# A change to a kernel

A Trainium2 kernel in raw Bass. Each change is traced through the code before it is run; then its result is given, and at the end why.

## The inputs

From the reference program:

~~~python
D_MODEL = 1024
BATCH = 1
SEQ = 512
DEPTH = 1
D_MIX = D_MODEL
D_ATTN = D_MIX // 2
D_LRU = D_MIX - D_ATTN
HEAD_DIM = 64
N_ATTN_HEADS = D_ATTN // HEAD_DIM
N_LRU_BLOCKS = 8
LRU_BLOCK = D_LRU // N_LRU_BLOCKS
CONV_WIDTH = 4
LRU_C = 8.0
Q_BLOCK = 128
N_GROUPS = 4
EXPERTS_PER_GROUP = 4
N_EXPERTS = N_GROUPS * EXPERTS_PER_GROUP
TOP_K_IN_GROUP = 2
D_EXPERT = D_MODEL // 2
LN_EPS = 1e-5
RMS_EPS = 1e-6
NEG_INF = -1e30
DEEPNORM_ALPHA = (2.0 * DEPTH) ** 0.25
DEEPNORM_BETA = (8.0 * DEPTH) ** -0.25
D_IN = 3 * D_ATTN + N_ATTN_HEADS + 2 * D_LRU
_first_inputs = first_inputs
_narrow_inputs = first_inputs
GRID_W = 64
CTX_LEN = 256
NA_HEADS = 8
NA_WIN_R = 8
NA_WIN_C = 16
GQA_HEADS = 8
GQA_KV_HEADS = 2
ROPE_THETA = 10000.0
N_EXPERTS_2 = 32
TOP_K = 4
D_FF = D_MODEL
SWIGLU_LIMIT = 7.0
SWIGLU_ALPHA = 1.702
EXPERT_BLOCK = 128
NORM_EPS = 1e-6
NA_WIDTH = NA_HEADS * HEAD_DIM
GQA_WIDTH = GQA_HEADS * HEAD_DIM
GQA_KV_WIDTH = GQA_KV_HEADS * HEAD_DIM
def setup_inputs(seed=0):
    out = dict(first_inputs(seed))
    for name, value in second_inputs(seed + 1).items():
        if name != "x":
            out[name + "_2"] = value
    return out
def setup_inputs(seed=0):
    import zlib
    import numpy as np
    out = dict(_drawn_inputs(seed))
    spreads = {}
    factors = {'ctx_2': 6.953,
     'c_ctx_2': 2.818,
     'b_mod_2': 8.0,
     'g_pre_mix_2': 8.0,
     'g_post_mix_2': 8.0,
     'g_pre_ffn_2': 8.0,
     'g_post_ffn_2': 28.038,
     'rpb_2': 51.382,
     'g_qnorm_2': 8.0,
     'g_knorm_2': 8.0,
     'b_router_2': 47.466,
     'b_gu_2': 43.319,
     'b_dn_2': 64.0}
    for name, (base, spread) in spreads.items():
        noise = np.random.default_rng([zlib.crc32(name.encode()), seed]).standard_normal(out[name].shape)
        drawn = base * np.exp(spread * noise) if base else spread * noise
        out[name] = __import__('jax').numpy.asarray(drawn.astype(out[name].dtype))
    for name, factor in factors.items():
        out[name] = (out[name] * factor).astype(out[name].dtype)
    return out
~~~

## The kernel

This version passes the check below. Parts that the changes do not touch are left out, as marked.

~~~python
from collections import namedtuple
from contextlib import ExitStack, contextmanager
import concourse.bass as bass
from concourse import mybir
F32 = mybir.dt.float32
F32R = mybir.dt.float32r
I32 = mybir.dt.int32
U32 = mybir.dt.uint32
ALU = mybir.AluOpType
ACT = mybir.ActivationFunctionType
AX = mybir.AxisListType
P = 128
D = 1024
KD = D // P
T = 512
TT = T // P
CTX = 256
TC = CTX // P
HD = 64
NH = 8
DA = 512
ALPHA = 2.0 ** 0.25
NEG = -1e30
SLOTS = 6
# ... lines 25 to 41 left out
    before = nc.snapshot_sems()
# ... lines 43 to 50 left out
def stream_sems(nc, ctx, prefix, used=None, after=None, offset=0):
    s = Parts()
    s.hi_made = nc.alloc_semaphore(name=f"{prefix}_hi_made")
    s.lo_made = nc.alloc_semaphore(name=f"{prefix}_lo_made")
    s.chunk_used = used if used is not None else nc.alloc_semaphore(name=(f"{prefix}_chunk_used"))
    s.after, s.offset = after, offset
    s.landed = [nc.alloc_semaphore(name=(f"{prefix}_landed{i}")) for i in range(SLOTS)]
    return s
def used_by(s, c, per=0, j=0):
    return s.after[c] if s.after is not None else per * j + (c + 1 + s.offset)
def load_chunk(sp, k, s, src, c, per=0, j=0):
    if per or c >= SLOTS:
        sp.wait_ge(s.chunk_used, used_by(s, c - SLOTS, per, j))
    dst = k.ring[:, c % SLOTS, :]
    if len(src.shape) == 3:
        dst = dst.rearrange("p (a b) -> p a b", a=src.shape[1])
# ... lines 67 to 79 stand in the diff
def chunk_halves(pe, k, s, c, width, per=0, j=0):
    pe.wait_ge(s.lo_made, per * j + c + 1)
    hi = k.hi_ring[:, c % HI_SLOTS, :].rearrange("p (a b) -> p a b", b=width)
    lo = k.ring_lo[:, c % SLOTS, :].rearrange("p (a b) -> p a b", b=width)
    return hi, lo
NBIAS = 6 * KD
# ... lines 86 to 170 left out
class Modulation:
    def __init__(self, nc, ctx, name, jobs, acc, psum, turns=1):
        self.jobs, self.acc, self.psum, self.turns = jobs, acc, psum, turns
        self.s = sems(nc, ctx, name, "used", "acc", "summed", "put", "stored", "chain")
        self.landed = [nc.alloc_semaphore(name=f"{name}_landed{i}") for i in range(SLOTS)]
# ... lines 176 to 182 left out
        self.per = -(-len(self.steps) // turns)
# ... lines 184 to 186 left out
    def load(self, k, sp):
        for n, ((_, piece), w, _) in enumerate(self.pieces):
            for q in range(NQ):
                c = n * NQ + q
                if c >= SLOTS:
                    sp.wait_ge(self.s.used, c - SLOTS + 1)
                src = w[0, q * 256:(q + 1) * 256, piece * D:(piece + 1) * D]
                sp.dma_start(k.ring[:, c % SLOTS, :].rearrange("p (k n) -> p k n", k=2),
                             src.rearrange("(k p) n -> p k n", p=P)).then_inc(self.landed[c % SLOTS], 16)
    def accumulate(self, k, dve, u):
        for n, q, kk, i in self.steps[u * self.per:(u + 1) * self.per]:
            c, group, acc = n * NQ + q, self.pieces[n][2], self.acc[i % NACC]
            dve.wait_ge(self.landed[c % SLOTS], 16 * (c // SLOTS + 1))
            chunk = k.ring[:, c % SLOTS, :].rearrange("p (k n) -> p k n", k=2)[:, kk, :]
            cond = self.jobs[i][3]
            scale = k.silu[:, KD * cond + 2 * q + kk:KD * cond + 2 * q + kk + 1]
# ... lines 203 to 210 left out
            if kk == 1 and i == group[-1]:
                dve.wait_ge(self.s.acc, self.steps.index((n, q, kk, i)) + 1)
                dve.sem_inc(self.s.used, 1)
# ... lines 214 to 225 left out
    def put(self, k, dve, jobs):
        for i in jobs:
            _, block, piece, _, kind, target, gain, _ = self.jobs[i]
            at = block * NBIAS + piece * KD
            bias, psum = k.bias_cols[:, at:at + KD], self.psum[i % 2]
            dve.wait_ge(self.s.summed, i + 1)
            if kind == "plain":
                dve.tensor_tensor(target, psum, bias, ALU.add).then_inc(self.s.put, 1)
                continue
            ins = dve.scalar_tensor_tensor(out=target, in0=psum, scalar=1.0, in1=bias, op0=ALU.add, op1=ALU.add)
            if kind == "gain":
                ins.then_inc(self.s.chain, 1)
                dve.wait_ge(self.s.chain, sum(job[4] == "gain" for job in self.jobs[:i + 1]))
# ... lines 239 to 266 left out
def normalise(nc, k, name, src, ntt, width, dst, centre, eps, gain=None, bias=None, store=None):
    halves = width // 512
    with stage(nc) as ctx:
# ... lines 270 to 278 left out
        def _(sp):
            if gain is not None:
                sp.dma_start(gain_t, gain.partition_broadcast(P)).then_inc(s.rows, 16)
            if bias is not None:
                sp.dma_start(bias_t, bias.partition_broadcast(P)).then_inc(s.rows, 16)
# ... lines 284 to 289 left out
        def _(dve):
# ... lines 291 to 306 left out
            if gain is not None:
                dve.wait_ge(s.rows, 16 * (1 + (bias is not None)))
# ... lines 309 to 325 left out
def turn(nc, k, name, src, ntt, nk, scale, shift, hi, lo, plain=None):
    n = ntt * P
    with stage(nc) as ctx:
        s = sems(nc, ctx, name, "turned", "whole", "hi", "lo")
        whole = k.pair[:, :, 0:n]
        block = ctx.enter_context(nc.Block())
        @block.tensor
        def _(pe):
            for i in range(nk):
                if i >= 2:
                    pe.wait_ge(s.whole, i - 1)
                for t in range(ntt):
                    ins = pe.transpose(k.psum[:, i % 2, t * P:(t + 1) * P], src[:, t, i * P:(i + 1) * P], k.ident[:])
                ins.then_inc(s.turned, 1)
        @block.scalar
        def _(act):
            for i in range(nk):
                act.wait_ge(s.turned, i + 1)
                if plain is None and i >= 2:
                    act.wait_ge(s.lo, i - 1)
                out = plain[:, i, :] if plain is not None else whole[:, i % 2, :]
                bias = shift[:, i:i + 1] if shift is not None else 0.0
                if shift is not None:
                    ins = act.activation(out, k.psum[:, i % 2, 0:n], ACT.Identity, bias=bias, scale=scale[:, i:i + 1])
                elif scale is not None:
                    ins = act.activation(out, k.psum[:, i % 2, 0:n], ACT.Identity, scale=scale[:, i:i + 1])
                else:
                    ins = act.activation(out, k.psum[:, i % 2, 0:n], ACT.Copy)
                ins.then_inc(s.whole, 1)
                if plain is None:
                    act.wait_ge(s.whole, i + 1)
                    act.activation(hi[:, i, :], whole[:, i % 2, :], ACT.Copy).then_inc(s.hi, 1)
        @block.vector
        def _(dve):
            if plain is None:
                for i in range(nk):
                    dve.wait_ge(s.hi, i + 1)
                    dve.tensor_tensor(lo[:, i, :], whole[:, i % 2, :], hi[:, i, :].bitcast(F32),
                                      ALU.subtract).then_inc(s.lo, 1)
def project(nc, k, name, chunks, on_dve=False, rows=None, loads=()):
# ... lines 366 to 371 left out
    after = [sum(o[0] <= n for o in outs) for n in range(len(chunks))]
    stores = [m for m, (_, use, _) in enumerate(outs) if "store" in use]
    with stage(nc) as ctx:
        s = sems(nc, ctx, name, "multiplied", "emptied", "chain", "rows")
        stored = [nc.alloc_semaphore(name=f"{name}_stored{i}") for i in range(4)] if stores else []
        ss = stream_sems(nc, ctx, name, used=s.multiplied, after=after)
# ... lines 378 to 447 left out
def column_chunk(w, first, width=256):
# ... lines 449 to 460 left out
def forget_gates(nc, k, a, u, z, cum, t1, t2, t3, t4):
    first = 3 * DA
    with stage(nc) as ctx:
        s = sems(nc, ctx, "fg", "loaded", "split", "multiplied", "biased", "exp", "chain", "done")
# ... lines 465 to 481 left out
        def _(act):
            act.wait_ge(s.multiplied, 1)
            act.wait_ge(s.loaded, 32)
            act.activation(z, k.psum[0:NH, 0, :], ACT.Identity, bias=b_f).then_inc(s.biased, 1)
            act.wait_ge(s.biased, 1)
            act.wait_ge(s.biased, 2)
            act.activation(t1, t1, ACT.Exp, scale=-1.0).then_inc(s.exp, 1)
        @block.vector
        def _(dve):
# ... lines 491 to 494 left out
            dve.tensor_tensor(w_lo, w, w_hi.bitcast(F32), ALU.subtract).then_inc(s.split, 1)
            dve.wait_ge(s.biased, 1)
            dve.scalar_tensor_tensor(out=t1, in0=z, scalar=-1.0, in1=z, op0=ALU.mult,
                                     op1=ALU.max).then_inc(s.biased, 1)
# ... lines 499 to 504 left out
def rg_lru(nc, k, a, xb, gb, xc, r, ig, gl, out):
    NJ = DA // P
    HW = HD
    with stage(nc) as ctx:
# ... lines 509 to 580 left out
        def _(act):
            act.wait_ge(s.lam, 1)
            act.activation(e, e, ACT.Exp, scale=-1.0).then_inc(s.lam_exp, 1)
            for i, (t, b, j) in enumerate((t, b, j) for t, b in ((r, "b_rg"), (ig, "b_ig")) for j in range(NJ)):
                act.wait_ge(s.gates, i + 1)
                act.activation(t[:, j, :], k.psum[:, i, :], ACT.Sigmoid, bias=col(k, b, j)).then_inc(s.gated, 1)
            act.wait_ge(s.cubic, 1)
            act.activation(flat(gl), flat(gl), ACT.Tanh, scale=0.7978845608028654).then_inc(s.tanh, 1)
# ... lines 589 to 591 left out
            for j in range(NJ):
                act.activation(xc[:, j, :], r[:, j, :], ACT.Tanh, scale=rate[:, j:j + 1]).then_inc(s.tanh_a, 1)
            act.wait_ge(s.tanh_a, NJ)
            for j in range(NJ):
                act.activation(r[:, j, :], r[:, j, :], ACT.Exp, scale=rate[:, j:j + 1]).then_inc(s.tanh_a, 1)
            act.wait_ge(s.variance, 1)
            act.activation(flat(xc), flat(gb), ACT.Sqrt).then_inc(s.root, 1)
def attention(nc, k, name, units, probs, turned, beside=None):
# ... lines 600 to 602 left out
    with stage(nc) as ctx:
# ... lines 604 to 657 left out
        def _(dve):
            link = chain(dve, s.chain)
            def find_max(u):
                dve.wait_ge(s.scored, u + 1)
                if units[u]["bias"] is not None:
                    bias = units[u]["bias"]
# ... lines 664 to 669 left out
            def scale(u):
# ... lines 671 to 690 left out
        def _(act):
            def exp(u):
# ... lines 693 to 698 left out
                act.activation(probs[:, u % 2, 0:n], logits[:, u % 2, 0:n], ACT.Exp,
                               bias=neg_max[:, u % 2:u % 2 + 1],
                               accum_out=total[:, u % 4:u % 4 + 1]).then_inc(s.exp_done, 1)
            def read_turned(u):
                if u >= 2:
                    act.wait_ge(s.mixed, u - 1)
                for i, (g0, g1) in enumerate(groups[u]):
                    m = upto[u] - len(groups[u]) + i
                    act.wait_ge(s.turned, m + 1)
                    act.activation(turned[:, u % 2, g0:g1, :].rearrange("p g n -> p (g n)"),
                                   k.psum[:, 4 + m % 2, 0:(g1 - g0) * P], ACT.Copy).then_inc(s.turned_read, 1)
# ... lines 710 to 714 left out
def norm_branches(nc, k, name, branches, squares):
    NJ = DA // P
    with stage(nc) as ctx:
        s = sems(nc, ctx, name, "squared", "summed", "chain", "mean", "root", "whole", "hi")
        block = ctx.enter_context(nc.Block())
        @block.vector
        def _(dve):
            link = chain(dve, s.chain)
            flat = lambda t: t.rearrange("p j n -> p (j n)")
            for b, (whole, _, _, _) in enumerate(branches):
                dve.tensor_tensor(flat(squares[b]), flat(whole), flat(whole), ALU.mult).then_inc(s.squared, 1)
# ... lines 726 to 729 left out
            for b, (whole, gain, _, _) in enumerate(branches):
# ... lines 731 to 733 left out
                for j in range(NJ):
                    dve.scalar_tensor_tensor(out=whole[:, j, :], in0=whole[:, j, :], scalar=col(k, gain, j),
                                             in1=rstd, op0=ALU.mult, op1=ALU.mult).then_inc(s.whole, 1)
# ... lines 737 to 747 left out
        def _(act):
# ... lines 749 to 751 left out
            for b, (whole, _, hi, _) in enumerate(branches):
                act.wait_ge(s.whole, NJ * (b + 1))
                act.activation(hi.rearrange("p j n -> p (j n)"), whole.rearrange("p j n -> p (j n)"),
                               ACT.Copy).then_inc(s.hi, 1)
def split_tiles(nc, k, name, tiles):
    with stage(nc) as ctx:
# ... lines 758 to 761 left out
        def _(act):
            for whole, hi, _ in tiles:
                act.activation(flat(hi), flat(whole), ACT.Copy).then_inc(s.hi, 1)
# ... lines 765 to 769 left out
def block_one_mixer(nc, k, a):
    w_1, w_2 = a["w_ada"], a["w_mod_2"]
    g_mix, g_ffn = col(k, "g_mix", 0, KD), col(k, "g_ffn", 0, KD)
    mod, gate = k.mod, k.gate_rows
# ... lines 774 to 790 left out
    def area(first, n, cols, dtype=F32):
        t = (k.arena if dtype is F32 else k.arena_r)[:, first:first + n * cols]
        return t.rearrange("p (a b) -> p a b", a=n)
    xn = area(0, TT, D)
# ... lines 795 to 811 left out
    for first, kind, put in ((gate0, "F", lambda h: put_f(xb, 2 * h, 3)), (gate0 + DA, "F", lambda h: put_f(gb, 2 * h)),
                             (0, "F", lambda h: put_f(q, 2 * h, scale=HD ** -0.5)), (DA, "F", lambda h: put_f(kf, 2 * h)),
                             (2 * DA, "T", lambda h: put_t(v, 256 * h))):
# ... lines 815 to 823 left out
    for h in range(NH):
        rows, j = slice(HD * (h % 2), HD * (h % 2) + HD), h // 2
        for t in range(TT):
            n = (t + 1) * P
            units.append(dict(
# ... lines 829 to 831 left out
                bias=None, n=n, v=[v[:, g, h * HD:(h + 1) * HD] for g in range(t + 1)],
# ... lines 833 to 857 left out
def route(nc, k, name, u, routers, experts, top, groups):
    E, G = experts, groups
    W = E + G
    R = k.route
    NI = R.max_items + 1
    with stage(nc) as ctx:
# ... lines 864 to 877 left out
        w, bias, logits = take(KD, W), take(W), take(TT, W)
        scores, hits, cand = take(TT, E), take(TT, E), take(TT, E)
        best, first, chosen = take(TT, top), take(TT), take(top, TT, E)
# ... lines 881 to 891 left out
        def _(sp):
            c = 0
            for ws, bs in routers:
# ... lines 895 to 897 left out
                sp.dma_start(bias[:, c:c + n], bs.partition_broadcast(P)).then_inc(s.loaded, 16)
# ... lines 899 to 928 left out
        def _(dve):
# ... lines 930 to 941 left out
            if G:
                glog = logits[:, :, 0:G]
                first_max(glog, G, g_best, g_hits, g_cand, g_hot)
                dve.tensor_tensor(g_shift, glog, wide(g_best, 2, G), ALU.subtract).then_inc(s.gexp_in, 1)
# ... lines 946 to 966 left out
            dve.sem_inc(s.chosen, 1)
            dve.tensor_tensor(shifted, best, wide(best[:, :, 0], 2, top), ALU.subtract).then_inc(s.wexp_in, 1)
# ... lines 969 to 981 left out
            link(dve.tensor_tensor(start, upto, blocks, ALU.subtract))
# ... lines 983 to 989 left out
            link(dve.tensor_scalar(upto[:, E - 1:E], upto[:, E - 1:E], 1.0, None, ALU.subtract))
# ... lines 991 to 1010 left out
            listed = k.psum[:, 3, 0:NI]
            link(dve.tensor_scalar(dest, listed, 0.0, None, ALU.is_equal))
            link(dve.tensor_scalar(dest, dest, k.token[:, 0:1], None, ALU.mult))
            link(dve.tensor_tensor(dest, dest, listed, ALU.add))
            link(dve.tensor_scalar(empty, listed, 0.0, float(top * T + 1), ALU.is_equal, ALU.mult))
# ... lines 1016 to 1028 stand in the diff
    def area(first, n, cols, dtype=F32):
# ... lines 1030 to 1036 stand in the diff
    h_hi, h_lo = area(9216, FK, P, F32R), area(10240, FK, P, F32R)
    ysb = area(11264, 2, 512)
    bias_hl = k.arena_r[0:64, 12288:15360]
    bias_raw = k.arena[0:64, 15360:18432]
    sel_up = [k.arena_r[0:64, 18432 + P * p:18432 + P * (p + 1)] for p in range(2)]
    sel_down = k.arena_r[0:64, 18432 + 2 * P:18432 + 3 * P]
    idx = k.arena[:, 18432 + 3 * P:18433 + 3 * P].bitcast(I32)
    to_row = k.arena[:, 18433 + 3 * P:18434 + 3 * P].bitcast(I32)
    UP, YB, TB = 0, 4, 6
    with stage(nc) as ctx:
        s = sems(nc, ctx, name, "idx", "to_row", "settled", "gathered", "x_turned", "x_whole", "x_hi", "x_lo", "clipped", "part_read",
                 "line_done", "sig", "h_part", "h_turned", "h_hi", "h_lo", "y_put", "y_stored", "y_free", "bias", "bias_hi",
                 "bias_lo", "sel_up", "sel_down")
        ss = stream_sems(nc, ctx, name, offset=SLOTS)
# ... lines 1051 to 1055 left out
        def _(sp):
            if biased:
                for half in range(2):
                    c = 0
                    for b in m.bias:
                        sp.dma_start(bias_raw[32 * half:32 * half + b.shape[0], c:c + b.shape[1]], b).then_inc(s.bias, 16)
                        c += b.shape[1]
            def up(e, groups, c0, per, j):
                for c, g, kh in chunks(j, groups, c0):
                    _, w, first, _ = groups[g]
                    src = w[bass.ds(e, 1), kh * 512:(kh + 1) * 512, first:first + 512]
                    load_chunk(sp, k, ss, src.rearrange("a (k p) n -> p (a k) n", p=P), c, per, j)
            def down(e, c0, per, j):
                for q in range(nB):
                    src = m.down[bass.ds(e, 1), q * 256:(q + 1) * 256, :]
                    load_chunk(sp, k, ss, src.rearrange("a (k p) n -> p (a k) n", p=P), c0 + q, per, j)
            def expert(j):
                return sp.value_load(R.expert_i[0:1, bass.ds(j, 1)], min_val=0, max_val=m.experts - 1)
# ... lines 1074 to 1077 left out
            with sp.Fori(0, PAIRS) as i:
                for p in (1, 2):
                    j = 2 * i + p
                    with sp.If(j < n):
                        e = expert(j)
                        up(e, A, -nB, PER, j)
                        down(expert(j - 1), nA - nB, PER, j)
                        up(e, C, nA, PER, j)
            down(expert(n - 1), -nB, PER, n)
        @block.gpsimd
        def _(pool):
            n = pool.value_load(R.last[0:1, 0:1], min_val=0, max_val=R.max_items - 1) + 1
            def gather(j, first=False):
                if not first:
# ... lines 1092 to 1094 left out
                if not first:
                    pool.wait_ge(s.x_turned, j)
                pool.sem_inc(s.settled, 1)
                pool.indirect_dma_start(xg, None, m.x, bass.IndirectOffsetOnAxis(ap=idx.bitcast(U32), axis=0)
                                        ).then_inc(s.gathered, 16)
            def scatter(j):
# ... lines 1101 to 1103 left out
                pool.sem_inc(s.settled, 1)
# ... lines 1105 to 1107 left out
                pool.sem_inc(s.y_free, 1)
            pool.sem_inc(s.y_put, 1)
            pool.sem_inc(s.y_free, 1)
# ... lines 1111 to 1120 left out
        def _(pe):
            n = pe.value_load(R.last[0:1, 0:1], min_val=0, max_val=R.max_items - 1) + 1
            def turn_x(j, first=False):
                pe.wait_ge(s.gathered, 16 * j + 16)
                if not first:
                    pe.wait_ge(s.h_lo, j - 1)
                    pe.wait_ge(s.x_whole, j)
                for kk in range(KD):
                    ins = pe.transpose(k.psum[:, TB + kk // 4, (kk % 4) * P:(kk % 4 + 1) * P],
                                       xg[:, kk * P:(kk + 1) * P], k.ident[:])
                ins.then_inc(s.x_turned, 1)
            def turn_h(j):
                pe.wait_ge(s.h_part, len(A) * j + len(A))
                pe.wait_ge(s.x_whole, j + 2)
                for kk in range(FK):
                    ins = pe.transpose(k.psum[:, TB + kk // 4, (kk % 4) * P:(kk % 4 + 1) * P],
                                       h[:, kk * P:(kk + 1) * P], k.ident[:])
                ins.then_inc(s.h_turned, 1)
            def up(p, groups, c0, per, j, before=None):
                for c, g, kh in chunks(j, groups, c0):
                    if before is not None and c - c0 == HT_BEFORE:
                        before()
                    bank, _, _, bias_col = groups[g]
                    w = chunk_halves(pe, k, ss, c, 512, per, j)
                    out = k.psum[:, UP + bank, :]
                    if kh == 0 and biased:
# ... lines 1147 to 1152 stand in the diff
            def down(j, c0, per, jj):
                pe.wait_ge(s.h_lo, jj)
                for q in range(nB):
                    w = chunk_halves(pe, k, ss, c0 + q, D, per, jj)
                    if q == 0:
                        pe.wait_ge(s.y_put, j + 1)
                        if biased:
                            pe.wait_ge(s.sel_down, jj)
                            for hf in range(2):
                                pe.matmul(k.psum[:, YB + hf, :], sel_down,
                                          bias_hl[:, m.down_bias + 512 * hf:m.down_bias + 512 * hf + 512],
                                          start=True, stop=False)
                    for kk in range(2):
                        kf = 2 * q + kk
                        for hf in range(2):
                            ins = split3(pe, k.psum[:, YB + hf, :], (h_hi[:, kf, :], h_lo[:, kf, :]),
                                         [x[:, kk, hf * 512:(hf + 1) * 512] for x in w],
                                         kf == 0 and not biased, kf == FK - 1)
                    ins.then_inc(ss.chunk_used, 1)
            turn_x(0, True)
            pe.wait_ge(s.x_lo, 1)
            if biased:
# ... lines 1175 to 1179 left out
            for kk in range(KD):
                ins = pe.transpose(k.psum[:, TB + kk // 4, (kk % 4) * P:(kk % 4 + 1) * P],
# ... lines 1182 to 1184 left out
            with pe.Fori(0, PAIRS) as i:
                for p in (1, 2):
                    j = 2 * i + p
                    with pe.If(j < n):
                        pe.wait_ge(s.x_lo, j + 1)
                        pe.wait_ge(s.part_read, 2 * j - 1)
                        if biased:
                            pe.wait_ge(s.sel_up, j + 1)
                        up(p % 2, A, -nB, PER, j, before=lambda: turn_h(j - 1))
                        down(j - 1, nA - nB, PER, j)
                        turn_x(j + 1)
                        pe.wait_ge(s.part_read, 2 * j)
                        up(p % 2, C, nA, PER, j)
            turn_h(n - 1)
            down(n - 1, -nB, PER, n)
        @block.scalar
        def _(act):
            n = act.value_load(R.last[0:1, 0:1], min_val=0, max_val=R.max_items - 1) + 1
            def read_x(j, p, free=True):
# ... lines 1204 to 1215 stand in the diff
                if m.swiglu:
                    act.wait_ge(s.clipped, q + 1)
                    if free:
                        act.wait_ge(s.h_part, q)
                    act.activation(sig, gate, ACT.Sigmoid, scale=1.702).then_inc(s.sig, 1)
# ... lines 1221 to 1224 left out
            def read_h(j):
                act.wait_ge(s.h_turned, j + 1)
                for hf in range(FK // 4):
                    ins = act.activation(h_hi[:, 4 * hf:4 * hf + 4, :].rearrange("p k n -> p (k n)"),
                                         k.psum[:, TB + hf, :], ACT.Copy)
                ins.then_inc(s.h_hi, 1)
            def put_y(j, free=True):
                if free:
                    act.wait_ge(s.y_free, j + 1)
                for hf in range(2):
                    ins = act.activation(ysb[:, hf, :], k.psum[:, YB + hf, :], ACT.Copy)
# ... lines 1236 to 1242 stand in the diff
                    act.wait_ge(ss.chunk_used, SLOTS + nA)
                    sigmoid(0, 0, False)
                if c == nA + 2 and m.swiglu:
                    sigmoid(0, 0, False)
            with act.Fori(0, PAIRS) as i:
                for p in (1, 2):
                    j = 2 * i + p
# ... lines 1250 to 1256 stand in the diff
                                read_h(j - 1)
                            if l == nA + 2:
                                if m.swiglu:
                                    sigmoid(j, 0)
                                else:
                                    act.wait_ge(ss.chunk_used, PER * j + (SLOTS - nB + nA))
                                    sigmoid(j, 0)
                        act.wait_ge(ss.chunk_used, PER * j + (SLOTS + nA))
                        put_y(j - 1)
                        read_x(j + 1, (p + 1) % 2)
            if m.swiglu:
                sigmoid(n - 1, 1)
            make = [make_hi(act, k, ss, -nB + q, PER, n) for q in range(min(nB, HI_SLOTS))]
            read_h(n - 1)
            for q in range(len(make), nB):
                make_hi(act, k, ss, -nB + q, PER, n)
            act.wait_ge(ss.chunk_used, PER * n + SLOTS)
            put_y(n - 1)
        @block.vector
        def _(dve):
            n = dve.value_load(R.last[0:1, 0:1], min_val=0, max_val=R.max_items - 1) + 1
            def select(dst, j, sem):
                dve.tensor_scalar(dst, wide(k.half_row[:, 0], 1, P), R.expert_f[0:64, bass.ds(j, 1)], None,
# ... lines 1280 to 1286 stand in the diff
                    part = slice(4 * hf, 4 * hf + 4)
                    ins = dve.tensor_tensor(h_lo[:, part, :].rearrange("p k n -> p (k n)"), k.psum[:, TB + hf, :],
                                            h_hi[:, part, :].rearrange("p k n -> p (k n)").bitcast(F32), ALU.subtract)
                ins.then_inc(s.h_lo, 1)
            def clip(j, half, used):
                dve.wait_ge(ss.chunk_used, used + SLOTS)
# ... lines 1293 to 1307 left out
            def silu_up(j, used):
                dve.wait_ge(ss.chunk_used, used + SLOTS)
# ... lines 1310 to 1312 left out
                dve.sem_inc(s.h_part, 1)
            dve.sem_inc(ss.chunk_used, SLOTS)
            if biased:
                dve.wait_ge(s.bias, 32 * len(m.bias))
                dve.tensor_copy(bias_hl, bias_raw).then_inc(s.bias_hi, 1)
                dve.wait_ge(s.bias_hi, 1)
                dve.tensor_tensor(bias_hl[32:64, :], bias_raw[32:64, :], bias_hl[32:64, :].bitcast(F32),
                                  ALU.subtract).then_inc(s.bias_lo, 1)
                select(sel_up[0], 0, s.sel_up)
# ... lines 1322 to 1328 stand in the diff
                    if m.swiglu:
                        clip(0, 0, nA)
                    else:
                        silu_gate(0)
                if c == nA + 2 and m.swiglu:
                    glu(0, 0)
            with dve.Fori(0, PAIRS) as i:
                for p in (1, 2):
                    j = 2 * i + p
# ... lines 1338 to 1344 stand in the diff
                                    glu(j - 1, 1)
                                else:
                                    silu_up(j - 1, PER * j - nB)
                                if biased:
                                    select(sel_down, j - 1, s.sel_down)
                            if l == HT_BEFORE + 1:
                                lo_h(j - 1)
                            if l == nA + 2:
                                if m.swiglu:
                                    clip(j, 0, PER * j - nB + nA)
# ... lines 1355 to 1357 left out
                        if biased:
                            select(sel_up[(p + 1) % 2], j + 1, s.sel_up)
                        lo_x(j + 1, (p + 1) % 2)
            if m.swiglu:
                clip(n - 1, 1, PER * n - nB)
                glu(n - 1, 1)
            else:
                silu_up(n - 1, PER * n - nB)
            if biased:
                select(sel_down, n - 1, s.sel_down)
            done = min(nB, HI_SLOTS)
            for q in range(done):
                make_lo(dve, k, ss, -nB + q, PER, n)
            lo_h(n - 1)
            for q in range(done, nB):
                make_lo(dve, k, ss, -nB + q, PER, n)
def combine(nc, k, name, top, y, gate_dram=None):
    R = k.route
    NB = 4
    total = k.arena[:, 0:TT * D].rearrange("p (t d) -> p t d", t=TT)
    got = k.arena[:, TT * D:TT * D + NB * D].rearrange("p (b d) -> p b d", b=NB)
# ... lines 1379 to 1407 left out
                        dve.tensor_scalar(total[:, t, :], got[:, m % NB, :], wt, None, ALU.mult).then_inc(s.added, 1)
                if gate_dram is not None:
                    dve.wait_ge(s.added, (t + 1) * top)
                    link(dve.tensor_tensor(total[:, t, :], total[:, t, :], gate, ALU.mult))
                    dve.scalar_tensor_tensor(out=k.x[:, t, :], in0=k.x[:, t, :], scalar=ALPHA, in1=total[:, t, :],
                                             op0=ALU.mult, op1=ALU.add)
# ... lines 1414 to 1430 stand in the diff
GRID_W = 64
GRID_H = T // GRID_W
WIN_R, WIN_C = 8, 16
RPB_R, RPB_C = 2 * WIN_R - 1, 2 * WIN_C - 1
RPB_PAD = 64
RPB_SIZE = NH * RPB_R * RPB_C + 2 * RPB_PAD
NDR = 14
KV = 128
# ... lines 1439 to 1454 left out
def rotate_heads(nc, k, name, src, heads, ntt, n_rot, gain, scale, outs, scratch, tables):
    n = ntt * heads
    with stage(nc) as ctx:
# ... lines 1458 to 1465 left out
        def _(sp):
            sp.dma_start(g, gain.partition_broadcast(P)).then_inc(s.loaded, 16)
# ... lines 1468 to 1472 left out
        def _(dve):
# ... lines 1474 to 1479 left out
            link(dve.tensor_scalar(rstd, rstd, scale, None, ALU.mult))
# ... lines 1481 to 1484 left out
            for t in range(ntt):
                for h0, count, dst in outs:
                    x = src[:, t, h0:h0 + count, :]
                    if t >= n_rot:
                        dve.tensor_copy(dst(t), x)
                        continue
# ... lines 1491 to 1500 left out
                    dve.tensor_tensor(o[:, :, :, 0], p1, p2, ALU.subtract)
                    link(dve.tensor_tensor(o[:, :, :, 1], p3, p4, ALU.add))
def neighbour_bias(nc, k, a, table, mask):
    size = NH * RPB_R * RPB_C
    zeros = k.small[0:1, 0:RPB_PAD]
    with stage(nc) as ctx:
# ... lines 1507 to 1531 left out
        def _(sp):
# ... lines 1533 to 1538 left out
            for half in range(2):
                for h in range(NH):
                    first = RPB_PAD + (h * RPB_R + 1 - half) * RPB_C + WIN_C - 1 - (GRID_W - 1)
# ... lines 1542 to 1578 left out
def block_two_mixer(nc, k, a):
    def area(first, n, cols, dtype=F32):
        t = (k.arena if dtype is F32 else k.arena_r)[:, first:first + n * cols]
        return t.rearrange("p (a b) -> p a b", a=n)
    xn = area(0, TT, D)
# ... lines 1584 to 1591 left out
    KEYS = T + CTX
    ka, va, kvb = area(16384, 4, KEYS), area(19456, TT + TC, DA), area(22528, TT + TC, 2 * KV)
    qa, qb = area(0, 4, T), area(2048, TT, DA)
    def use_f(dst, j0, first, uu, tokens, scale=1.0):
# ... lines 1596 to 1630 left out
    qr, kr = area(4608, TT, DA), area(6656, TT + TC, KV)
# ... lines 1632 to 1635 left out
    kc = area(11520, TT + TC, KV)
# ... lines 1637 to 1639 left out
    qbt, kbt = area(11520, 4, T), area(13568, 1, KEYS)
    turn(nc, k, "tq", qr, TT, 4, None, None, None, None, plain=qbt)
    turn(nc, k, "tk", kr[:, 0:TT], TT, 1, None, None, None, None, plain=kbt[:, :, 0:T])
    turn(nc, k, "tkc", kr[:, TT:], TC, 1, None, None, None, None, plain=kbt[:, :, T:])
    table = k.arena[:, 4096:4096 + NH * NDR * GRID_W].rearrange("p (h j c) -> p h j c", h=NH, j=NDR)
    neighbour_bias(nc, k, a, table, k.arena[:, 11264:11264 + GRID_W])
    oa, ob = area(14336, 4, T), area(4096, 4, T)
# ... lines 1647 to 1649 left out
    for h in range(NH):
        rows, j = slice(HD * (h % 2), HD * (h % 2) + HD), h // 2
        for t in range(TT):
            q = qa[rows, j, t * P:(t + 1) * P]
            first = NDR - GRID_H - 2 * t
            units.append(dict(
                products=[(slice(0, T), q, ka[rows, j, 0:T], True, True),
                          (slice(T, KEYS), q, ka[rows, j, T:KEYS], True, True)],
                bias=table[:, h, first:first + GRID_H, :].rearrange("p j c -> p (j c)"), n=KEYS,
# ... lines 1659 to 1661 left out
    for h in range(NH):
        kv = h // 4
        rows = slice(HD * kv, HD * kv + HD)
        for t in range(TT):
            q = qbt[rows, h % 4, t * P:(t + 1) * P]
            units.append(dict(
                products=[(slice(0, T), q, kbt[rows, 0, 0:T], True, True),
                          (slice(T, KEYS), q, kbt[rows, 0, T:KEYS], True, True)],
                bias=None, n=KEYS, v=[kvb[:, g, KV + HD * kv:KV + HD * kv + HD] for g in range(TT + TC)],
                out=ob[HD * (h % 2):HD * (h % 2) + HD, h // 2, t * P:(t + 1) * P]))
    attention(nc, k, "gq", units, probs, turned)
    oat = (area(16384, 4, T, F32R), area(18432, 4, T, F32R))
    obt = (area(20480, 4, T, F32R), area(22528, 4, T, F32R))
    split_tiles(nc, k, "so", [(oa, *oat), (ob, *obt)])
    z = area(0, TT, D)
    gates = [area(4096, TT, D), area(8192, TT, D)]
# ... lines 1678 to 1690 left out
    zt = (area(4096, KD, T, F32R), area(8192, KD, T, F32R))
    y = area(12288, TT, D)
    turn(nc, k, "tz", z, TT, KD, None, None, *zt)
    project(nc, k, "out2", [dict(src=column_chunk(a["w_o_2"][0], 256 * h), uses=[use_t(y, 0, 256 * h, zt, T)])
                            for h in range(D // 256)])
    normalise(nc, k, "n2y", y, TT, D, y, False, 1e-6, gain=a["g_post_mix_2"][0])
    add_gated(nc, k, "ag2", y, k.gate_rows[2:3, :])
def copy_tiles(nc, k, name, dst, src):
    with stage(nc) as ctx:
        block = ctx.enter_context(nc.Block())
        @block.vector
# ... lines 1702 to 1715 stand in the diff
    normalise(nc, k, "n2f", f, TT, D, f, False, 1e-6, gain=a["g_post_ffn_2"][0])
    add_gated(nc, k, "ag3", f, k.gate_rows[3:4, :])
def program(nc, a, out, stop=None, start=None):
    with ExitStack() as ctx:
        def sb(name, shape, dtype=F32):
# ... lines 1721 to 1725 left out
        k.ring, k.ring_lo = sb_twice("ring", [P, SLOTS, CHUNK])
        k.hi_ring = sb("hi_ring", [P, HI_SLOTS, CHUNK], F32R)
        k.x = sb("x", [P, TT, D])
        k.ident, k.ones, k.before, k.causal = (sb(n, [P, P]) for n in ("ident", "ones", "before", "causal"))
        k.neg_sel = sb("neg_sel", [NH, NH, P])
        k.iota, k.token, k.half_row = sb("iota", [P, P]), sb("token", [P, TT]), sb("half_row", [64, 1])
        k.rows = sb("rows", [P, 2, D])
        k.pair = sb("pair", [P, 2, 512])
        k.small = sb("small", [P, 128])
        k.small_hi, k.small_lo = (sb(n, [P, KD, NH], F32R) for n in ("small_hi", "small_lo"))
        k.cols = sb("cols", [P, column_rows(a)[1]])
        k.bias_cols = sb("bias_cols", [P, 2 * NBIAS])
        k.silu = sb("silu", [P, 3 * KD])
        names = ("sh1", "sc1", "gt1", "sh2", "sc2", "gt2", "shc", "scc", "sh1_2", "sc1_2", "gt1_2", "sh2_2", "sc2_2",
                 "gt2_2")
        mods = sb("mods", [P, len(names), KD])
        k.mod = {n: mods[:, i, :] for i, n in enumerate(names)}
        k.arena, k.arena_r = sb_twice("arena", [P, ARENA])
        k.psum = ctx.enter_context(nc.psum_tensor("psum_all", [P, 8, 512], F32))
# ... lines 1745 to 1748 left out
        k.branch_gates = nc.dram_tensor("branch_gates", (2, T, D), F32).ap()
        k.rpb_pad = nc.dram_tensor("rpb_pad", (RPB_SIZE,), F32).ap()
        k.xn_dram = nc.dram_tensor("xn_dram", (T, D), F32).ap()
        k.y_dram = nc.dram_tensor("y_dram", (4 * T + P, D), F32).ap()
        k.gate_rows = nc.dram_tensor("gate_rows", (8, D), F32).ap()
        setup(nc, k, a)
        for stage_name, run in (("mix1", block_one_mixer), ("moe1", block_one_moe), ("mix2", block_two_mixer),
                                ("full", block_two_moe)):
            if start is not None:
                start = None if stage_name == start else start
                continue
# ... lines 1760 to 1771 left out
_INS = ["x", "c", "w_ada", "b_ada", "w_in", "b_f", "conv_w", "conv_b", "w_rg", "b_rg", "w_ig", "b_ig", "lru_lambda",
        "g_attn", "g_lru", "w_out", "ln1_g", "ln1_b", "w_grp", "b_grp", "w_exp", "b_exp", "w_e_gate", "w_e_up",
        "w_e_down", "ln2_g", "ln2_b", "c_2", "ctx_2", "c_ctx_2", "w_mod_2", "b_mod_2", "g_pre_mix_2",
        "g_post_mix_2", "g_pre_ffn_2", "g_post_ffn_2", "w_in_2", "rpb_2", "g_qnorm_2", "g_knorm_2", "w_out_a_2",
        "w_out_b_2", "w_o_2", "w_router_2", "b_router_2", "w_gu_2", "b_gu_2", "w_dn_2", "b_dn_2"]
def kernel(**inputs):
# ... lines 1778 to 1788 left out
    out = nc.dram_tensor("out_0_dram", (1, T, D), F32, kind="ExternalOutput").ap()
# ... lines 1790 to 1792 left out
~~~

## The check

Each version is built for the chip and then run in the instruction-level simulator with its race detector on. The run must end, and the outputs must be finite and agree with the reference within bounds. A version can fail by a data race, a semaphore race, a deadlock, NaN or inf, wrong values, a read of memory that it has not written, or a refusal by the build. The simulator fills memory that was never written with NaN and refuses most reads of bytes that still belong to an earlier tile.

## Change 1, to the kernel above

~~~diff
--- before.py
+++ after.py
@@ -67,13 +67,21 @@
     sp.dma_start(dst, src).then_inc(s.landed[c % SLOTS], 16)
 def landed(eng, s, c, per=0, j=0):
     eng.wait_ge(s.landed[c % SLOTS], (per // SLOTS) * 16 * j + 16 * (c // SLOTS + 1))
-def make_hi(act, k, s, c, per=0, j=0):
+def make_hi(act, k, s, c, per=0, j=0, whole=()):
     landed(act, s, c, per, j)
+    if c in whole:
+        act.wait_ge(s.hi_made, per * j + c)
+        act.sem_inc(s.hi_made, 1)
+        return
     if per or c >= HI_SLOTS:
         act.wait_ge(s.chunk_used, used_by(s, c - HI_SLOTS, per, j))
     act.activation(k.hi_ring[:, c % HI_SLOTS, :], k.ring[:, c % SLOTS, :], ACT.Copy).then_inc(s.hi_made, 1)
-def make_lo(dve, k, s, c, per=0, j=0):
+def make_lo(dve, k, s, c, per=0, j=0, whole=()):
     dve.wait_ge(s.hi_made, per * j + c + 1)
+    if c in whole:
+        dve.wait_ge(s.lo_made, per * j + c)
+        dve.sem_inc(s.lo_made, 1)
+        return
     raw = k.ring[:, c % SLOTS, :]
     dve.tensor_tensor(k.ring_lo[:, c % SLOTS, :], raw, k.hi_ring[:, c % HI_SLOTS, :].bitcast(F32),
                       ALU.subtract).then_inc(s.lo_made, 1)
@@ -1016,13 +1024,14 @@
             link(dve.scalar_tensor_tensor(out=dest, in0=dest, scalar=-1.0, in1=empty, op0=ALU.add, op1=ALU.add))
             link(dve.tensor_copy(R.dest[:, 0:NI], dest))
             link(dve.tensor_scalar(R.ids[:, 0:NI], R.dest[:, 0:NI], T - 1, None, ALU.bitwise_and))
-Experts = namedtuple("Experts", "width experts first second down bias down_bias swiglu scale shift x y")
+Experts = namedtuple("Experts", "width experts first second down bias down_bias swiglu whole x y")
 def experts(nc, k, name, m):
     R = k.route
     FK = m.width // P
     A, C = m.first, m.second
     nA, nC, nB = 2 * len(A), 2 * len(C), FK // 2
     PER = nA + nB + nC
+    WHOLE = m.whole
     assert PER % SLOTS == 0
     HT_BEFORE = nA - 1
     biased = m.bias is not None
@@ -1030,7 +1039,7 @@
         t = (k.arena if dtype is F32 else k.arena_r)[:, first:first + n * cols]
         return t.rearrange("p (a b) -> p a b", a=n)
     xg = k.arena[:, 0:D]
-    xw = area(1024, KD, P)
+    xw = [area(1024, KD, P), area(18944, KD, P)]
     x_hi, x_lo = [area(2048 + 2048 * p, KD, P, F32R) for p in range(2)], [area(3072 + 2048 * p, KD, P, F32R) for p in range(2)]
     h = k.arena[:, 6144:6144 + m.width]
     gate, line, sig, prod = (k.arena[:, 7168 + 512 * i:7680 + 512 * i] for i in range(4))
@@ -1147,6 +1156,10 @@
                         pe.matmul(out, sel_up[p], bias_hl[:, bias_col:bias_col + 512], start=True, stop=False)
                     for kk in range(4):
                         kd = 4 * kh + kk
+                        if c in WHOLE:
+                            raw = k.ring[:, c % SLOTS, kk * 512:(kk + 1) * 512]
+                            ins = pe.matmul(out, xw[p][:, kd, :], raw, start=kd == 0 and not biased, stop=kd == KD - 1)
+                            continue
                         ins = split3(pe, out, (x_hi[p][:, kd, :], x_lo[p][:, kd, :]), [x[:, kk, :] for x in w],
                                      kd == 0 and not biased, kd == KD - 1)
                     ins.then_inc(ss.chunk_used, 1)
@@ -1204,12 +1217,12 @@
                 act.wait_ge(s.x_turned, j + 1)
                 if free:
                     act.wait_ge(s.x_lo, j)
-                for kk in range(KD):
-                    ins = act.activation(xw[:, kk, :], k.psum[:, TB + kk // 4, (kk % 4) * P:(kk % 4 + 1) * P],
-                                         ACT.Identity, bias=m.shift[:, kk:kk + 1], scale=m.scale[:, kk:kk + 1])
+                for hf in range(2):
+                    ins = act.activation(xw[p][:, 4 * hf:4 * hf + 4, :].rearrange("p k n -> p (k n)"),
+                                         k.psum[:, TB + hf, :], ACT.Copy)
                 ins.then_inc(s.x_whole, 1)
                 act.wait_ge(s.x_whole, j + 1)
-                act.activation(x_hi[p].rearrange("p k n -> p (k n)"), xw.rearrange("p k n -> p (k n)"),
+                act.activation(x_hi[p].rearrange("p k n -> p (k n)"), xw[p].rearrange("p k n -> p (k n)"),
                                ACT.Copy).then_inc(s.x_hi, 1)
             def sigmoid(j, half, free=True):
                 q = len(A) * j + half
@@ -1236,7 +1249,7 @@
                 ins.then_inc(s.y_put, 1)
             read_x(0, 0, False)
             for c in range(nA + nC):
-                make_hi(act, k, ss, c)
+                make_hi(act, k, ss, c, whole=WHOLE)
                 if c == nA - 1:
                     read_x(1, 1)
                 if c == nA + 1 and not m.swiglu:
@@ -1250,7 +1263,7 @@
                     with act.If(j < n):
                         for l in range(PER):
                             c = l - nB
-                            make_hi(act, k, ss, c, PER, j)
+                            make_hi(act, k, ss, c, PER, j, WHOLE)
                             if m.swiglu and l == 1:
                                 sigmoid(j - 1, 1)
                             if l == HT_BEFORE + 1:
@@ -1280,7 +1293,7 @@
                                   ALU.is_equal).then_inc(sem, 1)
             def lo_x(j, p):
                 dve.wait_ge(s.x_hi, j + 1)
-                dve.tensor_tensor(x_lo[p], xw, x_hi[p].bitcast(F32), ALU.subtract).then_inc(s.x_lo, 1)
+                dve.tensor_tensor(x_lo[p], xw[p], x_hi[p].bitcast(F32), ALU.subtract).then_inc(s.x_lo, 1)
             def lo_h(j):
                 dve.wait_ge(s.h_hi, j + 1)
                 for hf in range(FK // 4):
@@ -1322,7 +1335,7 @@
                 select(sel_up[1], 1, s.sel_up)
             lo_x(0, 0)
             for c in range(nA + nC):
-                make_lo(dve, k, ss, c)
+                make_lo(dve, k, ss, c, whole=WHOLE)
                 if c == nA - 1:
                     lo_x(1, 1)
                 if c == nA + 1:
@@ -1338,7 +1351,7 @@
                     with dve.If(j < n):
                         for l in range(PER):
                             c = l - nB
-                            make_lo(dve, k, ss, c, PER, j)
+                            make_lo(dve, k, ss, c, PER, j, WHOLE)
                             if l == 1:
                                 if m.swiglu:
                                     clip(j - 1, 1, PER * j - nB)
@@ -1414,17 +1427,17 @@
 def moe_inputs(nc, k, name, centre, eps, scale, shift):
     xn = k.arena[:, 0:TT * D].rearrange("p (t d) -> p t d", t=TT)
     u = k.arena[:, TT * D:2 * TT * D].rearrange("p (k n) -> p k n", k=KD)
-    normalise(nc, k, name + "n", k.x, TT, D, xn, centre, eps,
+    normalise(nc, k, name + "n", k.x, TT, D, xn, centre, eps, gain=scale, bias=shift,
               store=[k.xn_dram[t * P:(t + 1) * P, :] for t in range(TT)])
-    turn(nc, k, name + "t", xn, TT, KD, scale, shift, None, None, plain=u)
+    turn(nc, k, name + "t", xn, TT, KD, None, None, None, None, plain=u)
     return u
 def block_one_moe(nc, k, a):
-    u = moe_inputs(nc, k, "m1", True, 1e-5, k.mod["sc2"], k.mod["sh2"])
+    u = moe_inputs(nc, k, "m1", True, 1e-5, k.gate_rows[5], k.gate_rows[4])
     k.route.max_items = 23
     route(nc, k, "r1", u, [(a["w_grp"][0], a["b_grp"][0]), (a["w_exp"][0], a["b_exp"][0])], 16, 2, 4)
     m = Experts(width=512, experts=16, first=[(0, a["w_e_gate"][0], 0, 0)],
-                        second=[(1, a["w_e_up"][0], 0, 0)], down=a["w_e_down"][0], bias=None, down_bias=None, swiglu=False,
-                        scale=k.mod["sc2"], shift=k.mod["sh2"], x=k.xn_dram, y=k.y_dram)
+                        second=[(1, a["w_e_up"][0], 0, 0)], down=a["w_e_down"][0], bias=None, down_bias=None, swiglu=False, whole=(),
+                        x=k.xn_dram, y=k.y_dram)
     experts(nc, k, "e1", m)
     combine(nc, k, "c1", 2, k.y_dram, k.gate_rows[1:2, :])
     normalise(nc, k, "n1c", k.x, TT, D, k.x, True, 1e-5, gain=a["ln2_g"][0], bias=a["ln2_b"][0])
@@ -1702,14 +1715,14 @@
         def _(dve):
             dve.tensor_copy(dst, src)
 def block_two_moe(nc, k, a):
-    u = moe_inputs(nc, k, "m2", False, 1e-6, k.mod["sc2_2"], k.mod["sh2_2"])
+    u = moe_inputs(nc, k, "m2", False, 1e-6, k.gate_rows[7], k.gate_rows[6])
     k.route.max_items = 47
     route(nc, k, "r2", u, [(a["w_router_2"][0], a["b_router_2"][0])], 32, 4, 0)
     w_gu = a["w_gu_2"][0]
     m = Experts(width=1024, experts=32, first=[(0, w_gu, 0, 0), (1, w_gu, 1024, 1024)],
                         second=[(2, w_gu, 512, 512), (3, w_gu, 1536, 1536)], down=a["w_dn_2"][0],
-                        bias=[a["b_gu_2"][0], a["b_dn_2"][0]], down_bias=2048, swiglu=True,
-                        scale=k.mod["sc2_2"], shift=k.mod["sh2_2"], x=k.xn_dram, y=k.y_dram)
+                        bias=[a["b_gu_2"][0], a["b_dn_2"][0]], down_bias=2048, swiglu=True, whole=(5,),
+                        x=k.xn_dram, y=k.y_dram)
     experts(nc, k, "e2", m)
     combine(nc, k, "c2", 4, k.y_dram)
     f = k.arena[:, 0:TT * D].rearrange("p (t d) -> p t d", t=TT)
~~~

### Trace

1. Hunks in order.
   - `make_hi` and `make_lo` gain `whole`. A listed chunk is not converted; `hi_made` and `lo_made` are raised by `sem_inc`.
   - `Experts` loses `scale` and `shift` and gains `whole`.
   - `xw` becomes two areas, at 1024 and 18944, of 1024 columns each.
   - The tensor engine's `up` gets a branch that multiplies `xw[p]` by the raw `k.ring` chunk.
   - `read_x` becomes two `ACT.Copy` reads of banks 6 and 7 into `xw[p]`. `lo_x` reads `xw[p]`.
   - The calls in the prologue and loop pass `WHOLE`. The epilogue calls do not.
   - `moe_inputs` gives `gain=scale, bias=shift` to `normalise` and none to `turn`. The callers pass rows 4 to 7 of `k.gate_rows`. Block two sets `whole=(5,)`, block one `()`.

2. Which chunk is 5? In block two `FK` = 8, so `nA` = 4, `nC` = 4, `nB` = 4 and `PER` = 12. The prologue has A at 0..3 and C at 4..7. The loop has A at -4..-1, down at 0..3 and C at 4..7. So 5 is always an up chunk of `C`, never a down chunk, whose path has no raw branch. The epilogue handles -4..-1 only, so omitting `WHOLE` there changes nothing.

3. Do the semaphore counts stay right? Prologue, c = 5: the scalar engine waits `hi_made` >= 5, met by chunks 0..4, then adds one to reach 6. At j = 1 the loop starts from 8 = 12 - 4, and at c = 5 the wait is for 17. Chunks -4..4 add nine, 8 + 9 = 17, so it is met and becomes 18. At j = 2, c = 5 gives 24 + 5 = 29, against 20 + 9 = 29. At the last j = n - 1 the form is the same, and the epilogue starts at 12n - 4. The `lo_made` numbers are identical.

4. Could the `sem_inc` overtake an earlier activation's increment, as the Trainium skill's PSUM page warns for sequencer increments that trail an engine instruction? The line `act.wait_ge(s.hi_made, per * j + c)` holds it until the earlier activations have completed. The vector engine has the matching `lo_made` wait. The next conversion is issued after the increment, so each threshold has one meaning.

5. Does the skipped `chunk_used` wait leave a slot unprotected? Chunk 5 writes no high slot. Chunk 6 makes its own wait, and `chunk_used` is raised by chunks in order. No conversion loses its guard.

6. Is the raw data still in the ring when the tensor engine reads it? `k.ring, k.ring_lo = sb_twice(...)` pairs names just as `arena, arena_r` does, so low halves overwrite raw ones in place. For chunk 5 the vector engine returns before that write, so slot 5 keeps the loaded floats. The load reaches the tensor engine through `landed` (scalar), `hi_made` (vector) and `lo_made` (in `chunk_halves`, still called first). The reload of slot 5 is chunk 11, which waits for chunk 5's `chunk_used`, attached to the last matmul `ins`. The new branch assigns `ins` before `continue`, so that increment exists.

7. Are the operands legal? `xw[p][:, kd, :]` is F32 [128, 128] and `raw` is F32 [128, 512]. Output is one 2 KiB bank. With `kk` = 3 the slice ends at 2048, the size that width 512 and four `kk` values already imply. Both operands are plain F32, so no mixed pair arises. Bias starts the group when `kh == 0`; `start` is false afterwards and `stop` comes at `kd` = 7. All eight `kd` terms are added once.

8. Can `xw[p]` be overwritten while item j's chunk 5 reads it? `read_x(j + 1, ...)` in body j overwrites the buffer of item j - 1. Before it stands `act.wait_ge(ss.chunk_used, PER * j + (SLOTS + nA))`; at j = 1 this is 12 + 6 + 4 = 22. The initial 6 plus prologue 8 make 14, and eight chunks of body 1 make 22, so item 0's chunk 5 is long finished. The first write of `xw[1]`, `read_x(1, 1)`, has no earlier reader. For the vector engine, `act.wait_ge(s.x_lo, j)` still precedes the write. One shared `xw` would have broken here, since `read_x(1, 1)` runs before item 0's chunk 5; two buffers close it.

9. Does the tensor engine see a complete `xw[p]`? It waits `x_lo` >= j + 1; the vector engine raised that after `x_hi`, which the scalar engine raised after `x_whole`. The prologue waits `x_lo` >= 1. The chain closes.

10. Does area 18944..19968 collide? `to_row` ends at 18818 and `sel_down` at 18816. Block two's mixer uses the arena up to 22528 + 6 * 256 = 24064, so the area fits. Whether any `R` table lies in this range is in left-out lines.

11. Do the two `read_x` copies cover the transposes? Bank 6 holds `kk` 0..3 and bank 7 `kk` 4..7, each 4 * 128 = 512 columns, in the same order as `xw[p]`. Modulation is removed here; is it lost? `xn_dram` now stores rows after gain and bias, and `m.x` is still that tensor, so gathered rows arrive modulated. `turn` takes its `scale is None` branch, a plain Copy, so the router also sees modulated data exactly once.

12. Is `normalise` able to take them? `k.gate_rows[5]` is a row of 1024, the same form as `a["ln2_g"][0]`. Rows go to [P, D] tiles, and `rows` is awaited for 32. Gain together with bias is already used by `n1c`, and gain without centring by `n2f`. Bias without centring, and store with gain, are new combinations whose body is partly left out; the printed loads treat each argument independently, and the printed wait, under `if gain is not None`, counts both rows.

13. Who writes `gate_rows` rows 4 to 7? Printed readers before the change include rows 1, 2 and 3. The tensor is already `(8, D)`, and `Modulation` has `put` and `stored` semaphores with an eighth job field. The job list and the store are left out. Eight rows fit four gates plus `sh2, sc2, sh2_2, sc2_2`, in the order of the indices 4, 5, 6, 7. The printed lines do not prove the writes; had they been absent, the first read would meet unwritten DRAM.

14. Weighing: the counts, buffers and operands of the raw chunk all close. The riskiest new access inside the experts is the tensor engine's read of `xw[p]`, closed by the `chunk_used` wait of `PER * j + (SLOTS + nA)`. The remaining risk is the unseen writer of rows 4 to 7, which the eight-row allocation makes likely to exist. A pass is forecast.

Verdict before the run: it passes the check (chance of passing: 77 in 100).

### Result

The version passed the check.

## Why change 1 passed

A near version failed with a semaphore race:

~~~text
SemaphoreRace: DVE (I-14185) waits for semaphore $124 e2_hi_made >= 5, which can be met by Activation (I-13886) (incremented it to 5) and also by Activation (I-13886) (incremented it to 5), Activation (I-13888) (incremented it to 6), Activation (I-13891) (incremented it to 7): on hardware the wait may pass after either.
~~~

From that version to this one:

~~~diff
--- before.py
+++ after.py
@@ -71,4 +71,5 @@
     landed(act, s, c, per, j)
     if c in whole:
+        act.wait_ge(s.hi_made, per * j + c)
         act.sem_inc(s.hi_made, 1)
         return
@@ -79,4 +80,5 @@
     dve.wait_ge(s.hi_made, per * j + c + 1)
     if c in whole:
+        dve.wait_ge(s.lo_made, per * j + c)
         dve.sem_inc(s.lo_made, 1)
         return
~~~

The riskiest spot is chunk 5, where `act.sem_inc(s.hi_made, 1)` follows chunk 4's activation on the same engine. That activation raises `hi_made` to 5 when it completes. The Trainium skill's PSUM page says the sequencer waits only for dispatch of earlier engine instructions. A bare increment can therefore land while the activation is still in flight. The vector engine's wait for chunk 4, `dve.wait_ge(s.hi_made, per * j + c + 1)`, needs 5. It could then pass on the increment meant as 6, before chunk 4's high half is written.

The near version lacked the added waits. Its message names that wait, `e2_hi_made >= 5`, with Activation increments to 5, 6 and 7. These are likely chunk 4's activation, chunk 5's bare increment and chunk 6's activation, which the message does not say. In this version `act.wait_ge(s.hi_made, per * j + c)` asks for 5 at c = 5 in the prologue and 17 at j = 1. Every earlier conversion has then completed, and chunk 6's activation is issued only after the increment. The rule comes from the skill page, and the message agrees.

`dve.wait_ge(s.lo_made, per * j + c)` does the same for the vector engine's subtractions and the tensor engine's `lo_made` wait. A version lacking only that line is not run.

On a chip. No chip run of this version is shown, and a pass in the simulator leaves that open.

The trace in hindsight. Step 4 decided it: it asked whether the `sem_inc` could overtake an earlier activation's increment and named the wait that holds it. Step 3's counts recompute: 5, then 17, then 29. Step 8's 22 also holds.

Step 10 is false where it says the mixer "uses the arena up to 22528 + 6 * 256 = 24064". The printed `area(22528, 4, T, F32R)` ends at 22528 + 2048 = 24576. Its conclusion that 19968 fits still stands.

Steps 10, 12 and 13 rested on left-out lines: the `R` tables, the body of `normalise`, and the writer of `gate_rows` rows 4 to 7. The pass settles these for the simulator run: no unwritten read, race or wrong value was reported there.

To carry over. When a step that raised a semaphore at an engine instruction's completion is replaced by a bare `sem_inc`, check that the `sem_inc` is ordered after all earlier engine-attached increments on that semaphore, as by a wait for their count on the same engine, or after the waits that those increments are to meet. Do this on each engine of the chain.
